# A change to a kernel

A Trainium2 kernel in Tile. Each change is traced through the code before it is run; then its result is given, and at the end why.

## The inputs

From the reference program:

~~~python
D_MODEL = 1024
BATCH = 1
SEQ = 2048
DEPTH = 1
CTX_LEN = 256
GRID_W = 64
D_FOURIER = 512
N_FOURIER_GROUPS = 4
FOURIER_GROUP = D_FOURIER // N_FOURIER_GROUPS
D_RET = 512
N_RET_HEADS = 4
RET_HEAD_DIM = D_RET // N_RET_HEADS
D_MIX = D_FOURIER + D_RET
IN_SPLITS = (D_FOURIER, 2 * D_FOURIER, 2 * D_FOURIER + D_RET,
             2 * D_FOURIER + 2 * D_RET, 2 * D_FOURIER + 3 * D_RET)
D_IN = 2 * D_FOURIER + 4 * D_RET
RET_CHUNK = 128
ROPE_BASE = 10000.0
QK_SCALE = RET_HEAD_DIM ** -0.5
EPS = 1e-6
kernel_name = "hymba_fnet_retnet_prefix_dit_block"
_drawn_inputs = setup_inputs
def setup_inputs(seed: int = 0) -> dict:
    key = jax.random.key(seed)
    ks = jax.random.split(key, 16)
    n = jax.random.normal
    base_gamma = 1.0 - 2.0 ** (-5.0 - np.arange(N_RET_HEADS, dtype=np.float32))
    base_logit = jnp.asarray(np.log(base_gamma / (1.0 - base_gamma)), jnp.float32)
    return {
        "x": n(ks[0], (BATCH, SEQ, D_MODEL), jnp.float32),
        "c": n(ks[1], (BATCH, D_MODEL), jnp.float32),
        "ctx": n(ks[2], (BATCH, CTX_LEN, D_MODEL), jnp.float32),
        "c_ctx": n(ks[3], (D_MODEL,), jnp.float32),
        "w_ada": n(ks[4], (DEPTH, D_MODEL, 3 * D_MODEL), jnp.float32) * (0.5 * D_MODEL ** -0.5),
        "b_ada": n(ks[5], (DEPTH, 3 * D_MODEL), jnp.float32) * 0.01,
        "g_pre": 1.0 + 0.02 * n(ks[6], (DEPTH, D_MODEL), jnp.float32),
        "g_post": 1.0 + 0.02 * n(ks[7], (DEPTH, D_MODEL), jnp.float32),
        "w_in": n(ks[8], (DEPTH, D_MODEL, D_IN), jnp.float32) * D_MODEL ** -0.5,
        "w_fourier": n(ks[9], (DEPTH, N_FOURIER_GROUPS, FOURIER_GROUP, FOURIER_GROUP), jnp.float32) * FOURIER_GROUP ** -0.5,
        "decay_logit": base_logit[None, None, :] + 0.05 * n(ks[10], (DEPTH, 2, N_RET_HEADS), jnp.float32),
        "ret_gn_gain": 1.0 + 0.02 * n(ks[11], (DEPTH, D_RET), jnp.float32),
        "w_out": n(ks[12], (DEPTH, D_MIX, D_MODEL), jnp.float32) * D_MIX ** -0.5,
    }
def setup_inputs(seed=0):
    import zlib
    import numpy as np
    out = dict(_drawn_inputs(seed))
    spreads = {}
    factors = {'b_ada': 4.183, 'g_pre': 5.489, 'g_post': 8.0, 'ret_gn_gain': 8.0}
    for name, (base, spread) in spreads.items():
        noise = np.random.default_rng([zlib.crc32(name.encode()), seed]).standard_normal(out[name].shape)
        drawn = base * np.exp(spread * noise) if base else spread * noise
        out[name] = __import__('jax').numpy.asarray(drawn.astype(out[name].dtype))
    for name, factor in factors.items():
        out[name] = (out[name] * factor).astype(out[name].dtype)
    return out
~~~

## The kernel

This version passes the check below. Parts that the changes do not touch are left out, as marked.

~~~python
import math
from contextlib import ExitStack
import numpy as np
import concourse.bass as bass
import concourse.tile as tile
from concourse import mybir
from concourse._compat import with_exitstack
F32 = mybir.dt.float32
F32R = mybir.dt.float32r
AF = mybir.ActivationFunctionType
ALU = mybir.AluOpType
P = 128
DM = 1024
SEQ = 2048
CTX = 256
KT = DM // P
NH = 4
# ... lines 18 to 23 stand in the diff
@with_exitstack
def hymba_kernel(ctx: ExitStack, tc: tile.TileContext, a: dict, out: bass.AP):
    nc = tc.nc
    cst = ctx.enter_context(tc.tile_pool(name="cst", bufs=1))
    units = ctx.enter_context(tc.tile_pool(name="units", bufs=20))
    w4 = ctx.enter_context(tc.tile_pool(name="w4", bufs=4))
    w2 = ctx.enter_context(tc.tile_pool(name="w2", bufs=16))
    w1 = ctx.enter_context(tc.tile_pool(name="w1", bufs=2))
    st2 = ctx.enter_context(tc.tile_pool(name="st2", bufs=3))
    sml = ctx.enter_context(tc.tile_pool(name="sml", bufs=3))
    psp = ctx.enter_context(tc.tile_pool(name="psp", bufs=8, space=bass.MemoryType.PSUM))
    drm = ctx.enter_context(tc.tile_pool(name="drm", bufs=1, space=bass.MemoryType.DRAM))
    def unit(shape, dt, name):
        return units.tile(shape, dt, tag="unit", name=name)
    def wk(shape, name, dt=F32):
        return w2.tile(shape, dt, tag="w2", name=name)
    def ps(name, shape=(P, 512)):
        return psp.tile(list(shape), F32, tag="ps", name=name)
# ... lines 42 to 64 left out
    def x_load_t(t):
        xt = unit([P, KT, 256], F32, f"xtx{t}")
        nc.sync.dma_start(out=xt, in_=a["xT"][t])
        x_tiles[t] = xt
    def x_load_k(t):
        xks = []
        for b in range(2):
            xks.append(w4.tile([P, DM], F32, tag="w4", name="xk"))
# ... lines 73 to 83 left out
    def x_norm_rows(xt, rstd):
        pr = prs[0] = ps("pr", (P, 256))
        for b in range(2):
            nc.tensor.transpose(pr[:, b * P:(b + 1) * P],
                                rstd[:, b:b + 1].to_broadcast([P, P]), ident)
    def x_norm_mul(xt, rstd):
        pr = prs.pop(0)
        nc.vector.tensor_tensor(out=xt, in0=xt, in1=pr.unsqueeze(1).to_broadcast([P, KT, 256]),
                                op=ALU.mult)
    def mod(xt, kt, which, on_act=False):
# ... lines 94 to 99 left out
    def h_split(xt, nm, part=None, hl=None):
        if hl is None:
            hl = (unit([P, KT, 256], F32R, "hhi" + nm), unit([P, KT, 256], F32R, "hlo" + nm))
        ks = slice(None) if part is None else part
# ... lines 104 to 106 left out
    def w_units(nm):
        return [unit([P, 2, 2, 512], F32R, f"{nm}{u}") for u in range(4)]
    def w_split(wu, kt, raw, gain=None, eng=nc.vector, part=(0, 1)):
        hi, lo = wu[kt // 2][:, 0, kt % 2, :], wu[kt // 2][:, 1, kt % 2, :]
        if 0 in part:
            if gain is None:
                nc.scalar.copy(hi, raw)
            else:
                nc.scalar.activation(hi, raw, AF.Copy, scale=gain)
        if 1 not in part:
            return
        if gain is None:
            eng.tensor_tensor(out=lo, in0=raw, in1=hi.bitcast(F32), op=ALU.subtract)
        else:
            nc.vector.scalar_tensor_tensor(out=lo, in0=raw, scalar=gain, in1=hi.bitcast(F32),
                                           op0=ALU.mult, op1=ALU.subtract)
    def load_w(nm, src, col, gains=None):
        wu = w_units(nm)
        raws = {}
        def load(u):
            raws[u] = w4.tile([P, 2, 512], F32, tag="w4", name="wraw")
            nc.sync.dma_start(out=raws[u], in_=src[u * 256:(u + 1) * 256, col:col + 512]
                              .rearrange("(k p) n -> p k n", p=P))
        def split(u):
            raw = raws.pop(u)
            for j in range(2):
                kt = 2 * u + j
                w_split(wu, kt, raw[:, j, :], None if gains is None else gains[kt])
# ... lines 135 to 140 left out
    def proj_kt(o, hi, lo, tok, wu, kt, first, last):
        whi, wlo = wu[kt // 2][:, 0, kt % 2, :], wu[kt // 2][:, 1, kt % 2, :]
        mm(o, hi[:, kt, tok], whi, start=first, stop=False)
        mm(o, hi[:, kt, tok], wlo, start=False, stop=False)
        mm(o, lo[:, kt, tok], whi, start=False, stop=last)
    def proj(o, hi, lo, tok, wu):
        for kt in range(KT):
            proj_kt(o, hi, lo, tok, wu, kt, kt == 0, kt == KT - 1)
# ... lines 149 to 171 left out
    def kv_products(kf, kb, v):
        pf, pb = ps("pkvf"), ps("pkvb")
# ... lines 174 to 177 left out
    def scan(dst, prev, add, off):
        for h in range(NH):
            part = add(h) if callable(add) else add[:, h * P:(h + 1) * P]
            nc.vector.scalar_tensor_tensor(
                out=dst[:, h, :], in0=prev[:, h, :], scalar=CD[:, off + h:off + h + 1],
                in1=part, op0=ALU.mult, op1=ALU.add)
    def kv_operands(kr, v):
# ... lines 185 to 188 left out
        for j in range(2):
            hs = slice(2 * j, 2 * j + 2)
            hi, lo = (wk([P, 2, 2, P], n, F32R) for n in ("vhi", "vlo"))
# ... lines 192 to 197 left out
            lo_of(lo, t, hi)
            vs.append((hi, lo))
        return ks, vs
    def kv_both(ks, vs):
        pkv = [ps("pkv") for _ in range(2)]
        for h in range(NH):
            dst = pkv[h // 2][:, h % 2 * 256:h % 2 * 256 + 256]
            hi, lo = (t[:, h % 2] for t in vs[h // 2])
            mm(dst, ks[0][:, h, :], hi, start=True, stop=False)
            mm(dst, ks[0][:, h, :], lo, start=False, stop=False)
# ... lines 208 to 213 left out
    gp_ = nc.gpsimd
# ... lines 215 to 221 left out
    xt0 = [unit([P, KT, 256], F32, f"xt0{i}") for i in range(2)]
# ... lines 223 to 225 left out
    def x0_sq(i, q, on_dve=False):
        if q == 0:
            sq0[i] = unit([P, KT, 256], F32, "sq")
# ... lines 229 to 236 left out
    def x0_sum(i, n=1):
        p1 = ps("pss", (P, 2))
# ... lines 239 to 247 left out
    def x0_rows(rstd):
        pr = ps("pr", (P, 256))
        for b in range(2):
            nc.tensor.transpose(pr[:, b * P:(b + 1) * P],
                                rstd[:, b:b + 1].to_broadcast([P, P]), ident)
        rb.append(pr)
# ... lines 254 to 259 left out
    def load_ada(kt):
        ada[kt] = unit([P, 2, KT, P], F32, "ada")
        nc.sync.dma_start(out=ada[kt], in_=a["ada_ss"][kt])
    def load_raw(kt, behind=None):
        raws[kt] = w4.tile([P, 2, 512], F32, tag="w4", name="wraw")
        if behind is not None:
            nc.gpsimd.tensor_copy(raws[kt][:, 0, 0:1], behind)
        nc.sync.dma_start(out=raws[kt], in_=a["w_in"][kt * P:(kt + 1) * P, 1536:2560]
# ... lines 268 to 273 left out
    def ada_rows(kt):
        pg = ps("pga", (P, 2 * P))
# ... lines 276 to 282 left out
    def ada_cols(kt):
        pm = ps("pm", (P, 2, 2))
        rows, m = arows.pop(kt), m_all[kt]
# ... lines 286 to 291 left out
    def w_hi(kt, js=(0, 1)):
# ... lines 293 to 295 left out
    def w_lo(kt, eng, js=(0, 1)):
        raw = raws[kt]
        for j in js:
            wu = (wk_u, wv_u)[j]
            hi, lo = wu[kt // 2][:, 0, kt % 2, :], wu[kt // 2][:, 1, kt % 2, :]
            eng.tensor_tensor(out=lo, in0=raw[:, j, :], in1=hi.bitcast(F32), op=ALU.subtract)
# ... lines 302 to 311 left out
    def mod_lo(i, kt):
        z, sh = xt0[i][:, kt, :], m_all[kt][:, 1 - i, 0:1]
        hi, lo = hl0[i][0][:, kt, :].bitcast(F32), hl0[i][1][:, kt, :]
        nc.vector.scalar_tensor_tensor(out=lo, in0=z, scalar=sh, in1=hi, op0=ALU.add,
                                       op1=ALU.subtract)
    def first_mm(i, kt, js=(0, 1)):
        hi, lo = hl0[i]
        for wu, acc in [((wk_u, pk), (wv_u, pv))[j] for j in js]:
            for b in range(2):
                proj_kt(acc[2 * i + b], hi, lo, slice(b * P, (b + 1) * P), wu, kt,
# ... lines 322 to 333 left out
    def log_decay():
# ... lines 335 to 339 left out
        gp_.tensor_tensor(out=z, in0=z, in1=e, op=ALU.mult)
        gp_.tensor_tensor(out=z2, in0=z, in1=z, op=ALU.mult)
        gp_.memset(hp, 1.0 / 15.0)
        for d in (13, 11, 9, 7, 5, 3, 1):
            gp_.tensor_tensor(out=hp, in0=hp, in1=z2, op=ALU.mult)
            gp_.tensor_scalar(out=hp, in0=hp, scalar1=1.0 / d, scalar2=None, op0=ALU.add)
    def log_decay_2():
        gp_.tensor_tensor(out=hp, in0=hp, in1=z, op=ALU.mult)
        gp_.tensor_scalar(out=hp, in0=hp, scalar1=-2.0, scalar2=None, op0=ALU.mult)
        gp_.tensor_scalar(out=lg, in0=dl, scalar1=0.0, scalar2=None, op0=ALU.min)
        gp_.tensor_tensor(out=lg, in0=lg, in1=hp, op=ALU.add)
        gp_.tensor_scalar(out=CD, in0=lg, scalar1=float(P), scalar2=None, op0=ALU.mult)
        for d, i, g, b in ((KF, 0, 0, 0.0), (KB, 1, 1, 0.0), (QF, 2, 0, LNQ), (QB, 3, 1, LNQ)):
            gp_.tensor_scalar(out=d, in0=lg[:, g * NH:(g + 1) * NH], scalar1=cidx[:, i:i + 1],
                              scalar2=b, op0=ALU.mult, op1=ALU.add)
    def silu_c():
        nc.vector.memset(csil32, 0.0)
        nc.scalar.activation(csil, c_col.rearrange("p (v k) -> p v k", v=2), AF.Exp, scale=-1.0)
        nc.vector.tensor_scalar(out=csil, in0=csil, scalar1=1.0, scalar2=None, op0=ALU.add)
        nc.vector.reciprocal(csil, csil)
        tt(csil, csil, c_col.rearrange("p (v k) -> p v k", v=2), ALU.mult)
        nc.vector.tensor_copy(csil32[:, :, 0:2], csil.rearrange("p v k -> p k v"))
    wk_u, wv_u = w_units("wk"), w_units("wv")
    hl0 = [[unit([P, KT, 256], F32R, f"h{n}{i}") for n in ("hi", "lo")] for i in range(2)]
    def keep_warm(n):
        pd = ps("pd", (P, P))
        for _ in range(n):
# ... lines 367 to 373 stand in the diff
    def h_store(t, xt):
        nc.sync.dma_start(out=d_h[t], in_=xt)
    def x_prep(t):
        xt, rstd = x_tiles.pop(t)
        x_norm_rows(xt, rstd)
        x_norm_mul(xt, rstd)
        for kt in range(KT):
            mod(xt, kt, 0)
        h_store(t, xt)
        hls[t] = h_split(xt, f"x{t}")
        if t in d_hl:
            for i in range(2):
                nc.sync.dma_start(out=d_hl[t][:, i], in_=hls[t][i].bitcast(F32))
    def x_tile(t):
        x_load_t(t)
        x_stats(t, x_load_k(t))
    state = {"Sf": None, "Sb": None}
# ... lines 391 to 407 left out
    def kv_tail1(c, kr, v, kf, kb):
        pt = ps("pkT")
# ... lines 410 to 425 left out
    bg = []
    FB = [(0, 8), (4, 12), (2, 10), (6, 14), (1, 9), (5, 13), (3, 11), (7, 15)]
    hraw, hcs = {}, {}
    def h_raw(t):
        hraw[t] = []
        for c in FB[t]:
            n = slice(c % 2 * P, c % 2 * P + P)
            for r in range(2):
                hr = wk([P, 4, P], f"hr{t}")
                nc.sync.dma_start(out=hr, in_=d_h[c // 2][:, 4 * r:4 * r + 4, n])
                hraw[t].append(hr)
# ... lines 437 to 439 left out
    def h_comb(t):
        a11, a12, a21, a22 = hraw.pop(t)
        A = hcs[t] = {}
        s1, s2 = wk([P, 4, P], "hs1"), wk([P, 4, P], "hs2")
        for n in ("A11", "A12", "S2"):
            A[n] = w4.tile([P, 2, 4, P], F32R, tag="w4", name=n)
        for n in ("S1", "S3"):
            u = unit([P, 2, 2, 4, P], F32R, n)
            A[n], A["A22" if n == "S1" else "S4"] = u[:, 0], u[:, 1]
        hl_split(A["A11"], a11)
        hl_split(A["A12"], a12)
        tt(s1, a21, a22, ALU.add)
        tt(s2, s1, a11, ALU.subtract)
        hl_split(A["S2"], s2)
        hl_split(A["S1"], s1)
        hl_split(A["A22"], a22)
        tt(a21, a11, a21, ALU.subtract)
        hl_split(A["S3"], a21)
        tt(a12, a12, s2, ALU.subtract)
        hl_split(A["S4"], a12)
    Bw = {}
    def b_load(r, g, i):
        raw = w4.tile([P, 2, 512], F32, tag="w4", name="braw")
        row = (4 * r + 2 * i) * P
        nc.sync.dma_start(out=raw, in_=a["w_in"][row:row + 256, 512 * g:512 * g + 512]
                          .rearrange("(k p) n -> p k n", p=P))
        return raw
    def b_split(n, i, raw):
        if i == 0:
            Bw[n] = [unit([P, 2, 2, 512], F32R, f"{n}{j}") for j in range(2)]
        hl_split(Bw[n][i], raw)
    def less(x, n, i):
        for j in range(2):
            tt(x, x, Bw[n][i][:, j].bitcast(F32), ALU.subtract)
    def b_plain(n, r, g):
        for i in range(2):
            b_split(n, i, b_load(r, g, i))
    def b_T1():
        for i in range(2):
# ... lines 479 to 490 stand in the diff
            x = b_load(1, 0, i)
            less(x, "T2", i)
            b_split("T4", i, x)
    def kr_of(p1, c):
        return rotary(p1, cs_load(c))
    d_dec = drm.tile([P, 3, NH, P], F32, name="d_dec")
    def decay_tables():
        idx = wk([P, 4, P], "idx")
        nc.sync.dma_start(out=idx, in_=a["idx"])
        tabs_ = [wk([P, NH, P], n) for n in ("D", "QFt", "QBt", "E")]
        for h in range(NH):
            lf, lb = lg[:, h:h + 1], lg[:, NH + h:NH + h + 1]
            for t, i, d, b in zip(tabs_, (0, 2, 3, 1), (lf, lf, lb, lb), (lnq, lnq, lnq, 0.0)):
                nc.scalar.activation(t[:, h, :], idx[:, i, :], AF.Exp, scale=d, bias=b)
        nc.gpsimd.tensor_tensor(out=tabs_[0], in0=tabs_[0], in1=tabs_[3], op=ALU.mult)
        for i in range(3):
            nc.sync.dma_start(out=d_dec[:, i], in_=tabs_[i])
# ... lines 508 to 512 left out
    def rg_of(p3, c):
        rg = wk([P, 512], "rg")
        nc.scalar.activation(rg, p3, AF.Silu)
        nc.sync.dma_start(out=d_rg[c], in_=rg)
    ckv, xk2 = [], []
    pend = []
    def first_tile():
        hi, lo = hl0[1]
        accs(2, pv)
        for b in range(2):
            proj(pv[2 + b], hi, lo, slice(b * P, (b + 1) * P), wv_u)
        for j in range(KT):
            w_split(wr_u, j, wr_raw[j], eng=gp_ if j in (1, 3) else nc.vector,
                    part=(0, 1) if j > 1 else (1,))
            if j in (0, 1, 3, 4):
# ... lines 528 to 532 left out
                else:
                    ckv.append(kv)
# ... lines 535 to 540 left out
        xk2.append(x_load_k(2))
        p3 = ps("pr")
        def gate(b, kts):
            for kt in kts:
                proj_kt(p3, hi, lo, slice(b * P, (b + 1) * P), wr_u, kt, kt == 0, kt == KT - 1)
# ... lines 546 to 550 left out
        xt = x_tiles.pop(1)[0]
        for kt in range(KT):
# ... lines 553 to 557 left out
        rg_of(p3, 0)
        pend[:] = [(0, *krv[0], *ops)]
        p3 = ps("pr")
        gate(1, range(KT))
        kv_tail1(*pend[0])
        kv_tail2(*pend[0])
        rg_of(p3, 1)
        pend[:] = [(1, *krv[1], *kv_operands(*krv[1]))]
    rb, pk, pv = [], [], []
    C, X = slice(1, 2), slice(0, 1)
    def accs(n, acc):
        acc += [ps(f"p0{len(acc)}") for _ in range(n)]
# ... lines 570 to 577 left out
    with tc.manual_schedule(engines={ENG.PE, ENG.DVE, ENG.Activation, ENG.Pool, ENG.SP}):
        pd = ps("pd", (P, P))
        for _ in range(6):
# ... lines 581 to 621 left out
        for kt in range(1, KT + 1):
# ... lines 623 to 644 left out
            if kt == KT - 3:
                x_load_t(1)
                wr_raw = []
                for j in range(KT):
                    wr_raw.append(wk([P, 512], "wrr"))
                    nc.sync.dma_start(out=wr_raw[j], in_=a["w_in"][j * P:(j + 1) * P, 2560:3072])
                xk1 = x_load_k(1)
                wr_u = w_units("wr")
            if kt == KT - 1:
                log_decay_2()
                for j in range(2):
                    w_split(wr_u, j, wr_raw[j], part=(0,))
        for m in m_all:
            shift.append(m[:, :, 0])
            scal.append(m[:, :, 1])
        h_store(0, xt0[1])
        first_tile()
        x_stats(2, xk2.pop())
    def gate_acc(kt):
        wa = w4.tile([P, DM], F32, tag="w4", name="wag")
# ... lines 665 to 671 left out
    def gate_fin():
        ones = wk([P, P], "ones")
        nc.vector.memset(ones, 1.0)
        for j in range(2):
            js = slice(j * 512, (j + 1) * 512)
            bg_, gp = wk([P, 512], "bg"), wk([P, 512], "gpost")
            nc.sync.dma_start(out=bg_, in_=a["b_gate"][:, js].to_broadcast([P, 512]))
            nc.sync.dma_start(out=gp, in_=a["g_post"][:, js].to_broadcast([P, 512]))
            pg = ps("pg")
            mm(pg, ones, GG[:, js], start=True, stop=True)
            tt(bg_, pg, bg_, ALU.add)
            tt(GG[:, js], bg_, gp, ALU.mult)
    def k_part(c, hi, lo, tok):
        p1 = ps("pk")
        proj(p1, hi, lo, tok, wk_u)
        return kr_of(p1, c)
    def v_part(c, hi, lo, tok):
        p2 = ps("pv")
        proj(p2, hi, lo, tok, wv_u)
        return v_of(p2, c)
    def rg_part(c, hi, lo, tok):
# ... lines 693 to 698 stand in the diff
            c = 2 * t + b
            tok = slice(b * P, (b + 1) * P)
            kr = k_part(c, hi, lo, tok)
            kv_tail1(*pend[0])
            v = v_part(c, hi, lo, tok)
            kv_tail2(*pend[0])
            pend[:] = [(c, kr, v, *kv_operands(kr, v))]
            if b == 0:
                x_prep(t + 1)
            if b == 1 and t + 2 < NT:
                x_tile(t + 2)
            if t == 3 and b == 0:
# ... lines 711 to 743 stand in the diff
        return R[j // 4][:, j % 4, :]
    def product(o, A, B, first):
        for kt in range(4):
            whi, wlo = B[kt // 2][:, 0, kt % 2, :], B[kt // 2][:, 1, kt % 2, :]
            for i, (x, w) in enumerate(((0, whi), (0, wlo), (1, whi))):
                mm(o, A[:, x, kt, :], w, start=(first and kt + i == 0),
                   stop=(kt + i == 5), skip_group_check=not first)
    def two(dst, x, y, sign):
        nc.vector.scalar_tensor_tensor(out=dst, in0=x, scalar=2.0, in1=y, op0=ALU.mult,
                                       op1=ALU.add if sign > 0 else ALU.subtract)
    def stt(dst, x, sc, y):
        nc.vector.scalar_tensor_tensor(out=dst, in0=x, scalar=sc, in1=y, op0=ALU.mult,
                                       op1=ALU.add)
    def copy_of(src, n):
        d = wk([P, 512], n)
        nc.scalar.copy(d, src)
        return d
    fgs = {}
    def fg_T(t, b):
        x, c = fgs.pop((t, b)), FB[t][b]
        pt = ps("pfT")
# ... lines 765 to 775 left out
    def f_tile(t):
        A, j = hcs.pop(t), FB[t][0]
        X = ps("pX")
        product(X, A["A11"], Bw["B11"], True)
        p1 = copy_of(X, "p1")
        if t:
            fg_T(t - 1, 1)
        else:
            kv_tail1(*pend[0])
        Y = ps("pY")
        product(Y, A["A12"], Bw["B21"], True)
        tt(blk(j), Y, p1, ALU.add)
        if t:
            fg_T(t - 1, 0)
        else:
            kv_tail2(*pend[0])
        product(X, A["S2"], Bw["T2"], False)
# ... lines 793 to 799 stand in the diff
            product(X, A["S3"], Bw["T3"], False)
            tt(p4, p4, X, ALU.add)
            f_second(j, p4)
            butterfly(t)
            last.update(X=X, Z=Z, A=A, u2=u2)
            return
        h_comb(t + 1)
        product(Z, A["S1"], Bw["T1"], True)
# ... lines 808 to 813 stand in the diff
        f_second(j, X)
        butterfly(t)
        if t + 2 < NT:
            h_raw(t + 2)
    def butterfly(t):
        i = t // 4
        if t % 4 == 1 or t % 4 == 3:
            j = i if t % 4 == 1 else i + 2
            tt(blk(j + 4), blk(j), blk(j + 4), ALU.subtract)
            two(blk(j), blk(j), blk(j + 4), -1)
        if t % 4 == 3:
            tt(blk(i + 2), blk(i), blk(i + 2), ALU.subtract)
            two(blk(i), blk(i), blk(i + 2), -1)
            tt(blk(10 + i), blk(10 + i), blk(14 + i), ALU.subtract)
            two(blk(14 + i), blk(14 + i), blk(10 + i), 1)
            for k in (8, 12):
                stt(blk(k + 2 + i), blk(k + 2 + i), -RH, blk(k + i))
                two(blk(k + i), blk(k + i), blk(k + 2 + i), -1)
    def put(u, i, src):
        nc.scalar.copy(u[:, 0, i, :], src)
        eng = nc.gpsimd if i else nc.vector
        eng.tensor_tensor(out=u[:, 1, i, :], in0=src, in1=u[:, 0, i, :].bitcast(F32),
                          op=ALU.subtract)
    def load_table(k):
        tb = unit([P, 2, 4, 256], F32R, f"tab{k}")
# ... lines 839 to 843 left out
    def ops_pair(r):
        p0, q0, p1, q1, an = PAIRS[r]
        c_, s_ = math.cos(an), math.sin(an)
        us = ops[r] = [unit([P, 2, 2, 512], F32R, f"op{r}{i}") for i in range(2)]
# ... lines 848 to 850 left out
        yield
        nc.scalar.activation(tb, blk(p1), AF.Copy, scale=s_)
        stt(tb, blk(q1), c_, tb)
        yield
        for i, op in enumerate((ALU.add, ALU.subtract)):
            for j, (x0, d) in enumerate(((p0, ta), (q0, tb))):
# ... lines 857 to 859 left out
                yield
    def ops_even():
        ops[0] = []
        for j in (2, 0):
            u = unit([P, 2, 2, 512], F32R, f"ope{j}")
            for i in range(2):
                put(u, i, blk(j + i))
            ops[0].append(u)
            yield
# ... lines 869 to 874 left out
    def fold_wf(ccs, wfa):
        weo.append(unit([P, 2, 2, 4, P], F32R, "weo"))
        for i, dst in enumerate((weo[0][:, 0], weo[0][:, 1])):
            pw = ps("pw")
            mm(pw, ccs[:, i, :], wfa, start=True, stop=True)
            p3 = pw.rearrange("p (g n) -> p g n", g=4)
            nc.scalar.copy(dst[:, 0], p3)
            lo_of(dst[:, 1], p3, dst[:, 0])
    def cls_T(r, g):
        tb, ops_ = tabs[r], ops[r]
        gs = slice(g * P, (g + 1) * P)
        pt = ps("pT")
# ... lines 887 to 902 left out
    def cls_y(r, T, g):
        th, tl = T
        pp, pq = ps("pp", (P, 258)), ps("pq", (P, 256))
        n = 256 if r else 258
        for dst, wm, cs in ((pp[:, :n], weo[0][:, 0], slice(0, n)),
                           (pq, weo[0][:, 1], slice(256, 512))):
# ... lines 909 to 916 left out
        if r:
# ... lines 918 to 920 left out
            s4 = sg[g].rearrange("p (m r e) -> p r m e", r=2, e=8)
            gate(s4[:, :, :, r], y4[:, 0])
            gate(s4[:, ::-1, ::-1, 8 - r], y4[:, 1])
        else:
            for i, op in enumerate((ALU.subtract, ALU.add)):
                tt(y12[:, i, 0:128], p_sb[:, 0:128], pq[:, 128:256], op)
                tt(y12[:, i, 128:255], p_sb[:, 129:256], pq[:, 1:128], op)
            s16 = sg[g].rearrange("p (m e) -> p m e", e=16)
            s8 = sg[g].rearrange("p (m e) -> p m e", e=8)
            gate(s16[:, :, 4], y12[:, 0, 0:128])
            gate(s16[:, ::-1, 12], y12[:, 1, 0:128])
            gate(s8[:, 0:129:128, 0], p_sb[:, 128:257:128])
            gate(s8[:, 1:128, 0], y12[:, 0, 128:255])
            gate(s8[:, 129:256, 0][:, ::-1], y12[:, 1, 128:255])
    gains = [None] * 4 + [gn_col[:, i:i + 1] for i in range(4)]
    chunks = {}
    class Chunk:
        pass
    hx, hq, qts = {}, {}, {}
# ... lines 940 to 946 stand in the diff
        hx[p, i] = w4.tile([P, 4, 256], F32, tag="w4", name=f"hx{p}")
        nc.sync.dma_start(out=hx[p, i], in_=d_h[p][:, 4 * i:4 * i + 4, :])
    def split_h(p, i):
        if (p, i) not in hx:
            return
        x = hx.pop((p, i))
        h = hq[p, i] = unit([P, 2, 4, 256], F32R, f"hq{p}")
        nc.scalar.copy(h[:, 0], x)
        lo_of(h[:, 1], x, h[:, 0])
    def load_sd(c):
        ch = chunk(c)
        ch.sd = unit([P, 4, NH, P], F32, f"sd{c}")
        nc.sync.dma_start(out=ch.sd.rearrange("p s h d -> p s (h d)"), in_=d_st[c])
        ch.rg = wk([P, 512], "rgl")
        nc.sync.dma_start(out=ch.rg, in_=d_rg[c])
    def half(o, hl, wu, part):
        for kt in range(4 * part, 4 * part + 4):
            proj_kt(o, hl[:, 0], hl[:, 1], slice(0, P), wu, kt, kt == 0, kt == KT - 1)
    def q_steps(p, rots=None):
        qts[p] = []
        cs = wk([P, 2, 256], "qcs")
        nc.sync.dma_start(out=cs, in_=a["rotq"][p])
        pq = []
        def q(s):
            if s % 2 == 0:
                pq.append(ps("pq"))
            o = pq[s // 2][:, s % 2 * 256:s % 2 * 256 + 256]
            for kt in range(KT):
                h = hq[p, kt // 4]
                whi = wq_u[kt // 2][:, 0, kt % 2, s * P:(s + 1) * P]
                wlo = wq_u[kt // 2][:, 1, kt % 2, s * P:(s + 1) * P]
                mm(o, whi, h[:, 0, kt % 4], start=(kt == 0), stop=False)
                mm(o, wlo, h[:, 0, kt % 4], start=False, stop=False)
                mm(o, whi, h[:, 1, kt % 4], start=False, stop=(kt == KT - 1))
            if s % 2:
                if rots is None:
                    rot_q(s // 2)
                else:
                    rots.append(lambda: rot_q(s // 2))
        def rot_q(j):
            src = pq[j].rearrange("p (a n) -> p a n", a=2)
            m1, m2, qt = (wk([P, 2, 256], n) for n in ("qa", "qb", "qt"))
            tt(m1, src, cs[:, 0, :].unsqueeze(1).to_broadcast([P, 2, 256]), ALU.mult)
            tt(m2, src, cs[:, 1, :].unsqueeze(1).to_broadcast([P, 2, 256]), ALU.mult)
            A, B = slice(0, 64), slice(64, P)
            for e, r in ((0, A), (1, B)):
                for dst, x, y, op in ((A, m1[r, 0], m2[r, 1], ALU.subtract),
                                      (B, m2[r, 0], m1[r, 1], ALU.add)):
                    eng = nc.gpsimd if dst == r else nc.vector
                    eng.tensor_tensor(out=qt[dst, e, :], in0=x, in1=y, op=op)
            qts[p].append(qt)
        return [lambda s=s: q(s) for s in range(4)]
    dec = []
    def retention(c):
        ch = chunks[c]
        sd, qt = ch.sd, qts[c // 2]
        tok = slice(c % 2 * P, c % 2 * P + P)
        DT = dec[0]
        wide = c < WIDE
        if wide:
            qh, ql = wk([P, NH, P], "qh", F32R), wk([P, NH, P], "ql", F32R)
            S2 = unit([P, 2, 2, NH, P], F32R, f"S2{c}")
            nc.scalar.copy(S2[:, 0, 0], sd[:, 2])
            for j in range(2):
                nc.scalar.copy(qh[:, 2 * j:2 * j + 2], qt[j][:, :, tok])
        yield
        Sb = state["Sb"]
        psc = ps("psc")
        for h in range(NH):
            mm(psc[:, h * P:(h + 1) * P], sd[:, 0, h, :], qt[h // 2][:, h % 2, tok],
               start=True, stop=True)
        if wide:
            for j in range(2):
                hs = slice(2 * j, 2 * j + 2)
                lo_of(ql[:, hs], qt[j][:, :, tok], qh[:, hs])
# ... lines 1022 to 1024 left out
        else:
            qd = [wk([P, NH, P], n) for n in ("qfT", "qbT")]
            for i, dst in enumerate(qd):
                for j in range(2):
                    hs = slice(2 * j, 2 * j + 2)
                    tt(dst[:, hs], qt[j][:, :, tok], dec[1][:, i, hs], ALU.mult)
        mk = wk([P, NH, P], "mk")
        tt(mk, psc.rearrange("p (h n) -> p h n", h=NH), DT, ALU.mult)
        yield
        po = ps("po")
# ... lines 1035 to 1037 left out
        if wide:
            pc = [ps(f"pc{j}") for j in range(2)]
# ... lines 1040 to 1068 left out
        yield
# ... lines 1070 to 1076 left out
        yield
        y = ch.y = unit([P, 2, KT, P], F32R, f"y{c}")
        pt = ps("pyT")
        for h in range(NH):
            nc.tensor.transpose(pt[:, h * P:(h + 1) * P], on[:, h, :], ident)
        p3 = pt.rearrange("p (h n) -> p h n", h=NH)
        nc.scalar.copy(y[:, 0, 4:8, :], p3)
        lo_of(y[:, 1, 4:8, :], p3, y[:, 0, 4:8, :])
# ... lines 1085 to 1092 left out
    def out_steps(c):
        ch = chunks[c]
        def o(j, part):
            if j == 0 and part == 0:
                ch.po = [ps(f"pout{i}") for i in range(2)]
                ch.ss = sml.tile([P, 2], F32, tag="oss", name="oss")
                ch.t = [wk([P, 512], f"t{i}") for i in range(2)]
            half(ch.po[j], ch.y, wo_u[j], part)
            if part == 1:
# ... lines 1102 to 1104 left out
    def out_fin(c):
        ch = chunks.pop(c)
# ... lines 1107 to 1111 left out
        if c == 0:
            xo = w4.tile([P, DM], F32, tag="w4", name="xo")
# ... lines 1114 to 1116 left out
            for j in range(2):
                js = slice(j * 512, (j + 1) * 512)
# ... lines 1119 to 1122 left out
        for j in range(2):
            js = slice(j * 512, (j + 1) * 512)
# ... lines 1125 to 1132 left out
    d_yf = drm.tile([NCH, P, 4, P], F32, name="d_yf")
    def spill(g):
        nc.sync.dma_start(out=d_yf[:, :, g, :].rearrange("c p n -> p c n"),
                          in_=sg[g].rearrange("p (c n) -> p c n", c=NCH))
    def w_load(src, col, n=4, first=0):
        raws_ = []
        for u in range(first, first + n):
            raws_.append(w4.tile([P, 2, 512], F32, tag="w4", name="wraw"))
            nc.sync.dma_start(out=raws_[-1], in_=src[u * 256:(u + 1) * 256, col:col + 512]
                              .rearrange("(k p) n -> p k n", p=P))
        return raws_
    LAG, QA = 2, 2
    N1 = NCH - 1
    rets = {}
    bg = []
    def pull(n):
        while n > 0 and bg:
            if next(bg[0], 0) == 0:
                bg.pop(0)
            else:
                n -= 1
    def gen(f):
        def w():
            f()
            yield 1
        return w()
    def gen1(g):
        for _ in g:
# ... lines 1161 to 1184 stand in the diff
        p5 = copy_of(Z, "p5")
        product(Z, A["S4"], Bw["B22"], False)
        fg_sum(NT - 1, 1, X, p5)
# ... lines 1188 to 1206 stand in the diff
            return cls_T(order_f[k], g)
        def Y(k, g, t):
            cls_y(order_f[k], t, g)
        pend = []
        for k in range(2):
            for g in range(4):
# ... lines 1213 to 1230 stand in the diff
        nc.sync.dma_start(out=dec[0], in_=d_dec[:, 0])
        nc.sync.dma_start(out=dec[1], in_=d_dec[:, 1:3])
        load_h(6, 0)
# ... lines 1234 to 1250 stand in the diff
        raw_o = w_load(a["w_out"], 0)
        def wo_split(j, kts, eng=nc.vector, part=(0, 1)):
            for kt in kts:
                w_split(wo_u[j], kt, raw_o[kt // 2][:, kt % 2, :], gains[kt], eng, part)
        def y15_split(g):
            y15 = chunks[N1].y
            src = sg[g][:, N1 * P:]
            nc.scalar.copy(y15[:, 0, g, :], src)
# ... lines 1259 to 1282 stand in the diff
                load_h(5, 0)
                load_h(5, 1)
                q2[2]()
        Y(*pend.pop(0))
        wo_split(0, (4, 5))
        for _ in rets.pop(N1):
            pass
        for g in range(3):
            y15_split(g)
        q2[3]()
        y15_split(3)
        wo_split(0, (6, 7))
        split_h(5, 0)
        split_h(5, 1)
        next(rets[N1 - 1])
        wo_u.append(w_units("wo1"))
        raw_o = w_load(a["w_out"], 512)
# ... lines 1300 to 1302 left out
    def chunk_step(i):
        c = N1 - i
        co, pq = c + LAG, c // 2 - 1
        if c % 2 and pq >= 0:
            if i > LAG:
                load_h(pq, 1)
            qn[pq] = q_steps(pq)
        if c % 2 == 0 and pq >= 1:
            load_h(pq - 1, 0)
# ... lines 1312 to 1324 left out
        if co == 0:
            plan.append("F0")
        for f in plan:
# ... lines 1328 to 1333 left out
            elif f[:3] == "wo1":
                wo_split(1, *{"a": ((0, 1), gp_), "b": ((2, 3), gp_), "c": (range(4, KT),)}[f[3]])
            elif f == "h1":
                split_h(pq, 1)
            elif f == "h0":
                if pq >= 1:
                    split_h(pq - 1, 0)
            elif f == "C":
                for _ in rets.pop(c + 1, ()):
                    pass
            elif f == "B-":
                next(rets[c + 1])
            elif c >= 0:
                if f == "P":
                    rets[c] = retention(c)
                next(rets[c])
# ... lines 1350 to 1353 left out
    with tc.manual_schedule(engines={ENG.PE}):
        for i in range(MAN, NCH + LAG):
            chunk_step(i)
def _tables():
# ... lines 1358 to 1371 left out
    tok = np.arange(SEQ)
    ar = (tok // 64)[:, None] * inv[None, :]
    ac = (tok % 64)[:, None] * inv[None, :]
    an = np.concatenate([ar, ac], 1)
    cos, sin = np.cos(an), np.sin(an)
    d["rot"] = np.stack([cos, -sin, sin], 1).reshape(NCH, P, 3, 64)
    d["rotq"] = np.stack([np.tile(f.T, (2, 1)) for f in (cos, sin)], 1).reshape(
        P, 2, NT, 256).transpose(2, 0, 1, 3)
    def ang(nn, ll):
        return 2 * np.pi * ((nn[:, None] * ll[None, :]) % SEQ) / SEQ
    n128, m128 = np.arange(P), 16 * np.arange(128)
    tabs = []
    for r in (2, 1, 5):
# ... lines 1385 to 1388 left out
        tabs.append(np.concatenate(cols, 1))
# ... lines 1390 to 1393 left out
    tabs.append(np.concatenate(cols, 1))
    t = np.stack(tabs).astype(np.float32).reshape(4, P, 1, 4, 256)
    hi = (((t.view(np.uint32) + 0x800) >> 12) << 12).view(np.float32)
    d["tabs"] = np.concatenate([hi, t - hi], 2)
    return {k: np.ascontiguousarray(v.astype(np.float32)) for k, v in d.items()}
def _layouts(i):
# ... lines 1400 to 1403 left out
    d["xT"] = x.reshape(NT, 256, KT, P).transpose(0, 3, 2, 1)
# ... lines 1405 to 1417 left out
    w = i["w_in"][0].copy()
    w[:, 1536:2048] = i["w_in"][0][:, 1536 + head.reshape(-1)]
    w[:, 1024:1536] = i["w_in"][0][:, 1024 + head.reshape(2, 2, 2, 64).transpose(0, 2, 1, 3)
                                   .reshape(-1)]
    d["w_in"] = w
# ... lines 1423 to 1426 left out
def _build(arrays):
# ... lines 1428 to 1431 left out
    out = nc.dram_tensor("out_0", (SEQ, DM), F32, kind="ExternalOutput").ap()
# ... lines 1433 to 1435 left out
def kernel(**inputs):
# ... lines 1437 to 1440 left out
    return r.results[0]["out_0"].reshape(1, SEQ, DM)
~~~

## The check

Each version is built for the chip and then run in the instruction-level simulator with its race detector on. The run must end, and the outputs must be finite and agree with the reference within bounds. A version can fail by a data race, a semaphore race, a deadlock, NaN or inf, wrong values, a read of memory that it has not written, or a refusal by the build. The simulator fills memory that was never written with NaN and refuses most reads of bytes that still belong to an earlier tile. Tile gives a tile its slot at its first write; tiles of one tag take their slots in the order in which the code first writes them, while other ready work may be reordered; a deadlock over slots is found when the kernel is built. The race detector takes semaphore waits and drains, with what follows from them, as order. Queue order serves between TensorE's matmuls and transposes, except in the row-tile case below; on another engine it does not order a compute instruction's write after an earlier compute instruction's read, whatever the distance. It also counts as data races, when nothing orders them, two engines on one PSUM bank and 32-partition quadrant, reads included; two matmuls from different row tiles of one tiling mode into one bank and quadrant; and two Pool instructions in which different Q7 cores both read or both write the same 16 partitions, the cores being counted from each operand's start partition. A wait on an engine's compute instruction covers its earlier compute instructions. Most reads of SBUF or PSUM bytes last written under another tensor's name are refused, padding included.

## Change 1, to the kernel above

~~~diff
--- before.py
+++ after.py
@@ -18,6 +18,7 @@
 NCH = SEQ // P
 NT = SEQ // 256
 WIDE = 12
+RG = 4
 EPS = 1e-6
 QK_SCALE = float(P) ** -0.5
 RH = 1.0 / math.sqrt(2.0)
@@ -367,7 +368,8 @@
             nc.tensor.transpose(pd, ident, ident)
     ENG = mybir.EngineType
     d_h = [drm.tile([P, KT, 256], F32, name=f"d_h{t}") for t in range(NT)]
-    d_hl = {t: drm.tile([P, 2, KT, 256], F32, name=f"d_hl{t}") for t in (7,)}
+    d_hl = {t: drm.tile([P, 2, KT, 256], F32, name=f"d_hl{t}") for t in range(RG, NT)}
+    d_wr = drm.tile([4, P, 2, 2, 512], F32, name="d_wr")
     d_st = [drm.tile([P, 4, 512], F32, name=f"d_st{c}") for c in range(NCH)]
     d_rg = [drm.tile([P, 512], F32, name=f"d_rg{c}") for c in range(NCH)]
     hls = {}
@@ -479,12 +481,15 @@
             x, y = b_load(0, 1, i), b_load(0, 0, i)
             tt(x, x, y, ALU.subtract)
             b_split("T1", i, x)
-    def b_T23():
+    def b_T2():
+        for i in range(2):
+            x = b_load(1, 1, i)
+            less(x, "T1", i)
+            b_split("T2", i, x)
+    def b_T3():
         for i in range(2):
             x, y = b_load(1, 1, i), b_load(0, 1, i)
             tt(y, x, y, ALU.subtract)
-            less(x, "T1", i)
-            b_split("T2", i, x)
             b_split("T3", i, y)
     def b_T4():
         for i in range(2):
@@ -693,6 +698,8 @@
         p3 = ps("pr")
         proj(p3, hi, lo, tok, wr_u)
         rg_of(p3, c)
+    jobs = {(4, 1): lambda: b_plain("B11", 0, 0), (5, 0): lambda: b_plain("B21", 1, 0),
+            (5, 1): b_T1, (6, 1): b_T2}
     for t in range(1, NT - 1):
         hi, lo = hls.pop(t)
         for b in range(2):
@@ -711,33 +718,31 @@
                 decay_tables()
             if 1 <= t <= 4:
                 gate_acc(2 * (t - 1) + b)
-            if t == 5 and b == 0:
-                gate_fin()
-            if t == NT - 2 and b == 1:
-                b_plain("B11", 0, 0)
-                b_plain("B21", 1, 0)
-            rg_part(c, hi, lo, tok)
+            if t == 1 and b == 1:
+                for u in range(4):
+                    nc.sync.dma_start(out=d_wr[u], in_=wr_u[u].bitcast(F32))
+            if (t, b) in jobs:
+                jobs[t, b]()
+            if t < RG:
+                rg_part(c, hi, lo, tok)
     hi, lo = hls.pop(NT - 1)
     toks = [slice(b * P, (b + 1) * P) for b in range(2)]
-    b_T1()
+    b_T3()
     krs = [k_part(NCH - 2, hi, lo, toks[0])]
     kv_tail1(*pend[0])
     krs.append(k_part(NCH - 1, hi, lo, toks[1]))
     kv_tail2(*pend[0])
-    b_T23()
+    b_plain("B22", 1, 1)
+    h_raw(0)
     v = v_part(NCH - 2, hi, lo, toks[0])
     pend[:] = [(NCH - 2, krs[0], v, *kv_operands(krs[0], v))]
+    h_comb(0)
     v = v_part(NCH - 1, hi, lo, toks[1])
-    h_raw(0)
+    b_T4()
+    h_raw(1)
     kv_tail1(*pend[0])
-    rg_part(NCH - 2, hi, lo, toks[0])
     kv_tail2(*pend[0])
     pend[:] = [(NCH - 1, krs[1], v, *kv_operands(krs[1], v))]
-    b_plain("B22", 1, 1)
-    h_comb(0)
-    h_raw(1)
-    b_T4()
-    rg_part(NCH - 1, hi, lo, toks[1])
     R = [unit([P, 4, 512], F32, f"R{i}") for i in range(4)]
     d_sg = drm.tile([4, P, SEQ], F32, name="d_sg")
     def blk(j):
@@ -793,7 +798,7 @@
         u2 = copy_of(X, "u2")
         Z = ps("pZ")
         if t == NT - 1:
-            wq_prep()
+            rg_prep()
             W = ps("pW")
             product(W, A["A22"], Bw["T4"], True)
             p4 = copy_of(W, "p4")
@@ -808,6 +813,8 @@
         p5 = copy_of(Z, "p5")
         product(X, A["S3"], Bw["T3"], False)
         fg_sum(t, 1, X, p5)
+        if t == 4:
+            gate_fin()
         product(Z, A["S4"], Bw["B22"], False)
         fg_sum(t, 0, Z, u2)
         product(X, A["A22"], Bw["T4"], False)
@@ -940,7 +947,7 @@
     def chunk(c):
         return chunks.setdefault(c, Chunk())
     def load_h(p, i):
-        if p in d_hl:
+        if p == NT - 1:
             hq[p, i] = unit([P, 2, 4, 256], F32R, f"hq{p}")
             nc.gpsimd.dma_start(out=hq[p, i], in_=d_hl[p][:, :, 4 * i:4 * i + 4, :])
             return
@@ -1161,24 +1168,39 @@
             yield 1
     def load_tab(k):
         tabs[order_f[k]] = load_table(k)
-    wq_u, raw_q, wfs, last = [], [], [], {}
-    def wq_load():
-        for kt in range(KT):
-            raw_q.append(wk([P, 512], "wqr"))
-            nc.sync.dma_start(out=raw_q[kt], in_=a["w_in"][kt * P:(kt + 1) * P, 1024:1536])
-    def wq_prep():
-        wq_u.extend(w_units("wq"))
-        for kt in range(KT):
-            w_split(wq_u, kt, raw_q[kt], eng=gp_ if kt % 2 else nc.vector)
-        load_h(7, 0)
-        load_h(7, 1)
+    wfs, last, rgh = [], {}, {}
+    def rg_load(c):
+        rgh[c] = [w4.tile([P, KT, P], F32R, tag="w4", name="rgh") for _ in range(2)]
+        for i in range(2):
+            nc.sync.dma_start(out=rgh[c][i].bitcast(F32),
+                              in_=d_hl[c // 2][:, i, :, c % 2 * P:c % 2 * P + P])
+    def rg_prep():
+        wr_u[:] = w_units("wr2")
+        for u in range(4):
+            nc.sync.dma_start(out=wr_u[u].bitcast(F32), in_=d_wr[u])
+        rg_load(NCH - 1)
         load_tab(0)
         wfs.extend(load_wf())
+        rg_load(NCH - 2)
+    def rg_rest():
+        for c in range(NCH - 1, 2 * RG - 1, -1):
+            p3 = ps("pr")
+            hi, lo = rgh.pop(c)
+            for kt in range(KT):
+                proj_kt(p3, hi, lo, slice(0, P), wr_u, kt, kt == 0, kt == KT - 1)
+                if kt == KT - 1:
+                    rg_of(p3, c)
+                    if c - 2 >= 2 * RG:
+                        rg_load(c - 2)
+                if kt % 2:
+                    yield 1
+    rg_gen = rg_rest()
+    def fill(n):
+        for _ in range(n):
+            next(rg_gen, 0)
     with tc.manual_schedule(engines={ENG.PE}):
         for t in range(NT):
             f_tile(t)
-            if t == NT - 2:
-                wq_load()
     with tc.manual_schedule(engines={ENG.PE, ENG.DVE, ENG.Activation, ENG.Pool, ENG.SP}):
         X, Z, A = last["X"], last["Z"], last["A"]
         product(Z, A["S1"], Bw["T1"], True)
@@ -1188,19 +1210,15 @@
         fg_sum(NT - 1, 0, Z, last["u2"])
         bg.append(gen1(ops_pair(2)))
         pull(9)
-        rots = []
-        q7 = q_steps(7, rots)
-        q7[0]()
-        q7[1]()
+        sg = [unit([P, SEQ], F32, f"sg{g}") for g in range(4)]
+        fill(4)
         fg_T(NT - 1, 1)
         fg_T(NT - 1, 0)
-        sg = [unit([P, SEQ], F32, f"sg{g}") for g in range(4)]
         for g in range(4):
             nc.sync.dma_start(out=sg[g], in_=d_sg[g])
-        q7[2]()
+        fill(2)
         fold_wf(*wfs)
-        q7[3]()
-        rots[0]()
+        fill(2)
         load_tab(1)
         bg.append(gen1(ops_pair(1)))
         def T(k, g):
@@ -1213,18 +1231,20 @@
                 pend.append((k, g, T(k, g)))
                 if len(pend) > 2:
                     Y(*pend.pop(0))
-                pull(2 - k)
-                if (k, g) == (0, 0):
-                    rots[1]()
+                fill(3)
+                pull(2)
                 if (k, g) == (0, 3):
                     bg.append(gen1(ops_pair(5)))
                     load_tab(2)
+        pull(9)
         load_tab(3)
-        while bg or pend:
-            pull(1)
-            if pend:
-                Y(*pend.pop(0))
-        bg.append(gen1(ops_even()))
+        raw_q = w_load(a["w_in"], 1024)
+        wq_u = w_units("wq")
+        for kt in range(KT):
+            bg.append(gen(lambda kt=kt: w_split(wq_u, kt, raw_q[kt // 2][:, kt % 2, :],
+                                                eng=gp_ if kt % 2 and kt < 7 else nc.vector)))
+        load_h(7, 0)
+        load_h(7, 1)
         load_sd(N1)
         dec.append(wk([P, NH, P], "DT"))
         dec.append(unit([P, 2, NH, P], F32, "dec"))
@@ -1234,17 +1254,19 @@
         load_h(6, 1)
         for g in range(4):
             pend.append((2, g, T(2, g)))
-            if g == 1:
-                rets[N1] = retention(N1)
-                next(rets[N1])
-            if g == 2:
-                next(rets[N1])
-            if len(pend) > 2:
+            Y(*pend.pop(0))
+            pull(3)
+        bg.append(gen1(ops_even()))
+        for f in q_steps(7):
+            if pend:
                 Y(*pend.pop(0))
+            f()
             pull(1)
-            if g == 3:
-                split_h(6, 0)
-                split_h(6, 1)
+        pull(9)
+        rets[N1] = retention(N1)
+        next(rets[N1])
+        split_h(6, 0)
+        split_h(6, 1)
         load_sd(N1 - 1)
         wo_u = [w_units("wo0")]
         q2 = q_steps(6)
@@ -1259,24 +1281,23 @@
             lo_of(y15[:, 1, g, :], src, y15[:, 0, g, :])
         for g in range(4):
             pend.append((3, g, T(3, g)))
-            if g < 3:
+            if g:
                 Y(*pend.pop(0))
             if g == 0:
                 next(rets[N1])
                 wo_split(0, (0, 1))
             if g == 1:
                 q2[0]()
+                next(rets[N1])
                 wo_split(0, (2, 3), part=(0,))
+            if g == 2:
+                wo_split(0, (2, 3), part=(1,))
                 next(rets[N1])
-                wo_split(0, (2, 3), part=(1,))
-            if g == 2:
                 q2[1]()
-                Y(*pend.pop(0))
             if g == 3:
                 rets[N1 - 1] = retention(N1 - 1)
                 next(rets[N1 - 1])
                 next(rets[N1 - 1])
-                Y(*pend.pop(0))
                 spill(0)
                 spill(1)
                 load_sd(N1 - 2)
~~~

### Trace

1. Hunks in order.
 - `RG = 4`; `d_hl` now covers t = 4..7; new DRAM tile `d_wr` [4,P,2,2,512].
 - `b_T23` splits into `b_T2` and `b_T3`.
 - A `jobs` table spreads B11, B21, T1, T2 over t = 4..6 (tags "unit", "w4").
 - The main loop stores `wr_u` to `d_wr` at (1,1), and runs `rg_part` only for t < 4. The tail is reordered.
 - `rg_prep` replaces `wq_prep`; `gate_fin` moves to `f_tile(4)`.
 - `load_h` tests `p == NT - 1`.
 - `rg_load`/`rg_rest`/`fill` compute the gates of chunks 15..8 late (w4 tiles `rgh`, one PSUM tile "pr").
 - The wq load and split, `q_steps(7)` and `retention(N1)` move later, and the Y/pull order changes.

2. Which `d_rg` chunks are written? `first_tile` writes 0 and 1. `rg_part` for t = 1..3 writes 2..7. `range(NCH - 1, 2 * RG - 1, -1)` is 15..8. All 16 are covered. Each chunk yields at kt = 1, 3, 5, 7, so 8 × 4 = 32 yields. The calls are `fill(4)`, `fill(2)`, `fill(2)` and 8 × `fill(3)` = 32. The 32nd `next` returns at kt = 7 of c = 8, after `rg_of(p3, c)`. Closed exactly, with nothing spare. `load_sd(15)` follows the loop, and Tile orders it on the DRAM tile.

3. Who writes what `rg_load` reads? c = 15..8 read `d_hl[7]` to `d_hl[4]`. `x_prep(t + 1)` at b = 0 with t = 3..6 makes tiles 4..7, and `if t in d_hl` stores both halves [P,KT,256] into `[:, i]`. The read `[:, i, :, c % 2 * P:...]` is [P,8,128], matching `rgh`. For p = 4..6, `load_h` still goes to `d_h` and `split_h`; without the new test `p == NT - 1` those would have changed path. Closed.

4. `d_wr`: `wr_u[u]` is [P,2,2,512] against `d_wr[u]` [P,2,2,512]. All eight kt splits finish inside `first_tile`, before t = 1. The reload goes into fresh tiles via `wr_u[:] = w_units("wr2")`, so the list seen by `rg_rest` is the new one. The generator body first runs at `fill(4)`, after `rg_prep`. Closed.

5. Is a DMA into an F32R tile through `.bitcast(F32)` legal on SP? The Trainium skill (DMA page) ties casts to GpSimd and says a float32r destination always casts. Here both sides are F32, so no cast is asked for. The stored bits came from F32R writes (`h_split`, `w_split`), so they return already rounded. The passing `load_h` used `nc.gpsimd.dma_start` into F32R, which raises the question whether the builder wants an F32R writer before an F32R matmul. The Trainium skill does not say, and `load_table`'s DMA is left out. This stays a residual risk of H.

6. w4 (four slots of 4 KiB; `rgh` is 8·128·4 = 4096 bytes).
 - In `f_tile(7)`, `rg_prep` comes after the products of A11, A12 and S2, so their three slots plus the spare serve `rgh` 15 and 14.
 - `rg_load(13)` follows chunk 15's last matmul, and so on; each load's slots wait only on earlier PE work.
 - `raw_q` takes four slots once `rgh` 9 and 8 are finished.
 - `load_h(6, 0)` then stands on the in-order SP queue waiting for a `raw_q` release. That comes from `w_split` through `pull(3)`, which needs only the earlier `raw_q` loads and the wq units. No SP instruction behind `load_h(6, *)` feeds those splits. No cycle.
 - The tag of `load_wf` and of `cls_T` temporaries is left out.

7. Units (20) before the Fourier phase.
 - (5,1): wk 4, wv 4, hls5 and hls6 4, xt7 1, B11/B21/T1 6: 19.
 - (6,1): wk/wv 8, hls6 and hls7 4, weights 8: 20, with hls6 already past its last reader, since `rg_part` no longer runs.
 - T3: 8 + 2 + 10 = 20.
 - After the two `k_part` calls wk frees 4; B22 gives 18 and `h_comb(0)` 20.
 - T4 follows `v_part(15)`, which frees wv 4 and hls7 2, giving 16. R and `h_comb(1)` then meet the same 14 + 4 + 2 as before.
 No wait points forward.

8. Units in the class phase.
 - `rg_prep` takes 4 + 1 where `wq_prep` took 4 + 2 + 1 (hq7 included). At that point B11, B21 and T2 have been read.
 - By load_tab(2): R 3, wr2 4, sg 4, weo 1, tab1 and op1 3, at worst op2 and tab0 3, plus tab2: 19. op2 and tab0 are freed by `T(0,3)`, which precedes.
 - After `pull(9)`: sg 4, weo 1, op5 2, tab2, tab3, hq7 2, sd, dec, wq 4 = 17 plus what is left of R. The printed `butterfly` and `ops_even` leave blocks 0..3, that is R0: 18. `ops_even` comes after T(2,3), so three are free by then.
 - wo0 is filled unit by unit as earlier.

9. w2 (16) in the tail. `h_raw(0)` now holds four slots through `kv_operands` of chunk 14. Visible holders: krs 2, h_raw 4, v 1, ks 2, vhi/vlo 4, with `t` on top: about 14 or 15. Chunk 13's operands were released by `kv_tail2` before. At `kv_tail1` of chunk 14, `h_raw(1)` holds four, as `h_raw(0)` did there before. The temporaries are partly left out; the printed ones fit.

10. Weight algebra. T2 = w(1,1) − T1 needs `Bw["T1"]`: made at (5,1), T2 at (6,1). `b_T3` takes `y - x` from fresh loads, the same value as before, since the old `less` came after the subtraction. T4 uses T2. The `b_T4` loads need one w4 slot at a time while A11, A12 and S2 hold three; one is left. Closed.

11. Pend and generators. After k = 0, 1, `pend` holds 2. In T(2,g) one is appended and one popped, staying at 2. `q_steps(7)` pops both, leaving 0. T(3): g = 1..3 pop (3,0)..(3,2), and the last `Y` takes (3,3). `spill(0)` and `spill(1)` come after their Y. ops_pair(1) shows 6 yields and gets 8 pulls in k = 0, before T(1,0). ops_pair(5) gets 8 plus `pull(9)`. The eight wq splits get 12 pulls before `q_steps(7)`. `ops_even` gets 4 + 9 before T(3,0). Lambdas bind `kt=kt`.

12. Retention 15: one `next` before T(3), then g = 0, 1, 2, and the rest in `rets.pop(N1)`, before `y15_split` needs `.y`. Chunk 14 reads `state["Sb"]` in its second stage at g = 3, after chunk 15's fourth stage at g = 2. WIDE is 12, so S2 does not apply. Closed.

13. `gate_fin` in `f_tile(4)`: GG was finished by t = 4, and `out_fin` reads it much later. Its `pg` comes where X, Z and a few transposes are live, under eight banks. `rg_rest` holds one bank between fills; T one and Y two beside it. Tile orders bank users. Memory for `wk("ones")` and four more is within w2.

14. Weighing: no fault follows from the printed lines. The riskiest new access is the SP load into `rgh[c][i].bitcast(F32)` feeding F32R matmuls. It closes on values by `hls[t][i].bitcast(F32)` having stored rounded bits. What remains is a builder refusal over its writer's dtype, then a slot cycle in unseen w2/w4 users. The forecast is a pass.

Verdict before the run: it passes the check (chance of passing: 66 in 100).

### Result

The version passed the check.

## Why change 1 passed

A near version read memory that it had not written, or went out of bounds:

~~~text
RuntimeError: Attempt to read data for sbuf tensor op51_4810 (id: 672) accessed memory that's potentially conflicting with
  - op11_4575 (line 38, id: 640)
~~~

From that version to this one:

~~~diff
--- before.py
+++ after.py
@@ -1233,8 +1233,9 @@
                     Y(*pend.pop(0))
                 fill(3)
-                pull(2 - k)
+                pull(2)
                 if (k, g) == (0, 3):
                     bg.append(gen1(ops_pair(5)))
                     load_tab(2)
+        pull(9)
         load_tab(3)
         raw_q = w_load(a["w_in"], 1024)
~~~

The easiest place to break is the `op5` pair that `T(2, g)` takes through `ops[r]`. `ops_pair` shows six yields: two for `ta` and `tb`, then four, one per `(i, j)`. It is appended at `(0, 3)` after that trip's pull, so only the k = 1 trips advance it.

The near version used `pull(2 - k)`, one step per trip there: four in all, ending with the `i = 0` half. With no later drain, the rest of the generator stayed at the head of `bg` when `T(2, 0)` was issued, ahead of that trip's `pull(3)`. The message fits: `op51_4810` was read while its bytes still belonged to `op11_4575`, so nothing had been written under its name. The reader is likely a `cls_T` instruction, which is left out.

Here `pull(2)` gives eight steps for six yields, and `pull(9)` would then drain whatever was left before `T(2, 0)`. Either alone should suffice by this count (not run separately). In the kernel before the change, `while bg or pend:` did the draining, so `2 - k` was harmless there.

The deciding rule, from the check's text and the message, is that most reads of bytes still belonging to an earlier tile are refused, this one included. A generator's writes exist only for the steps pulled.

On a chip. No chip run of this version is shown, and a pass in the simulator leaves that open.

The trace in hindsight. The forecast was right. Step 11 decided it: "ops_pair(5) gets 8 plus `pull(9)`" is the count that fails in the near version, which gives 4 against 6 yields. It stands there as one item among several; step 14 instead named the `rgh` load as the riskiest access. Step 10 has a sign reversed: `tt(y, x, y, ALU.subtract)` in `b_T3` takes `x - y`, not `y - x`; the line is the same in both versions, so the step's conclusion stands. The pass settles, for this build and simulator, step 5's doubt about an F32 DMA into bitcast F32R tiles, and the slot doubts of steps 6 to 9. Step 5's rounded bits rest partly on the left-out body of `h_split`, step 9 on left-out temporaries, and step 13's bank count on a rough tally.

To carry over. When a change removes a loop that drained a queue of generators, count the yields of each generator against the pulls left before the first reader of its tiles, including any pull rate that shrinks with the loop index.
